# A change to a kernel

A Trainium2 kernel in Tile for eight cores. Each change is traced through the code before it is run; then its result is given, and at the end why.

## The inputs

From the reference program:

~~~python
D_MODEL = 1024
BATCH = 1
SEQ = 512
DEPTH = 2
GRID_W = 64
CHUNK = 128
EPS = 1e-6
MIX_WIDTH = D_MODEL
RET_HEADS = 8
RET_DH = (MIX_WIDTH // 2) // RET_HEADS
RET_WIDTH = RET_HEADS * RET_DH
ROPE_BASE = 10000.0
NA_HEADS = 8
NA_DH = (MIX_WIDTH // 2) // NA_HEADS
NA_WIDTH = NA_HEADS * NA_DH
NA_WIN_R = 8
NA_WIN_C = 16
NA_QBLK = 16
AB_IN_DIM = 4 * RET_WIDTH + 3 * NA_WIDTH
SSD_INNER = 2 * D_MODEL
SSD_HEADDIM = 64
SSD_HEADS = SSD_INNER // SSD_HEADDIM
SSD_GROUPS = 4
SSD_HPG = SSD_HEADS // SSD_GROUPS
SSD_STATE = 128
SSD_CONV = 5
SSD_XBC = SSD_INNER + 2 * SSD_GROUPS * SSD_STATE
SSD_IN_DIM = SSD_INNER + SSD_XBC + 2 * SSD_HEADS
FFN_DIM = 2816
FFN_CONV = 3
N_EVEN = (DEPTH + 1) // 2
N_ODD = DEPTH // 2
kernel_name = 'hybrid_retention_natten_ssd_encoder'
~~~

The reference program's inputs, by name, type and shape, before any split over the cores:

~~~text
x: bfloat16 [1, 512, 1024]
norm_mix_pre: bfloat16 [2, 1024]
norm_mix_post: bfloat16 [2, 1024]
norm_ffn_pre: bfloat16 [2, 1024]
norm_ffn_post: bfloat16 [2, 1024]
ab_w_in: bfloat16 [1, 1024, 3584]
ab_ret_decay_logit: bfloat16 [1, 2, 8]
ab_ret_gn_g: bfloat16 [1, 512]
ab_na_rpb: bfloat16 [1, 8, 15, 31]
ab_w_out: bfloat16 [1, 1024, 1024]
c_w_in: bfloat16 [1, 1024, 5184]
c_conv_w: bfloat16 [1, 5, 3072]
c_conv_b: bfloat16 [1, 3072]
c_dt_bias: bfloat16 [1, 2, 32]
c_a_log: bfloat16 [1, 2, 32]
c_d_skip: bfloat16 [1, 32]
c_norm_g: bfloat16 [1, 2048]
c_w_out: bfloat16 [1, 2048, 1024]
ffn_w_up: bfloat16 [2, 1024, 5632]
ffn_conv_w: bfloat16 [2, 3, 5632]
ffn_conv_b: bfloat16 [2, 5632]
ffn_w_down: bfloat16 [2, 2816, 1024]
~~~

## The kernel

This version passes the check below. Parts that the changes do not touch are left out, as marked.

~~~python
import math
import numpy as np
import ml_dtypes
import concourse.bass as bass
from concourse import mybir
BF = mybir.dt.bfloat16
F32 = mybir.dt.float32
I32 = mybir.dt.int32
AF = mybir.ActivationFunctionType
ALU = mybir.AluOpType
AX = mybir.AxisListType
G = [list(range(8))]
ALL = ("core_a", "core_b", "hbm")
EPS = 1e-6
S = 512
D = 1024
FT = [(0, 128), (128, 128), (256, 96)]
NEG = -1e30
LN8 = math.log(8.0)
def input_shard_spec():
    return {
        "ab_ret_decay_logit": (None, None, ALL),
        "ab_ret_gn_g": (None, ALL),
        "ab_na_rpb": (None, ALL, None, None),
        "c_dt_bias": (None, None, ALL),
        "c_a_log": (None, None, ALL),
        "c_d_skip": (None, ALL),
        "c_norm_g": (None, ALL),
        "c_w_out": (None, ALL, None),
        "ffn_w_down": (None, ALL, None),
    }
# ... lines 32 to 71 left out
def kernel(tc, ins, outs):
# ... lines 73 to 76 left out
    V, A, P, T, SY = nc.vector, nc.scalar, nc.gpsimd, nc.tensor, nc.sync
    cst = {k: nc.inline_tensor(v, name="k_" + k) for k, v in _consts().items()}
    def bc(ap, n):
        return ap.unsqueeze(len(ap.shape)).broadcast_to(list(ap.shape) + [n])
    def hd(ap):
        return ap.rearrange("p (h d) -> p h d", h=4)
    from contextlib import ExitStack
    with ExitStack() as es:
# ... lines 85 to 87 left out
        def sb(shape, dt, name, tag=None, bufs=1):
            if tag is None:
                return pool_[0].tile(shape, dt, name=name)
            return wp.tile(shape, dt, name=name, tag=tag, bufs=bufs)
        def mm(shape=None, dt=F32):
            return pp.tile(shape or [128, 512], dt, name="mm", tag="mm", bufs=5)
        def aux(shape=None, dt=F32):
            return pp.tile(shape or [128, 512], dt, name="aux", tag="aux", bufs=3)
        evn = [0]
        def evac(o, i):
            evn[0] += 1
            if evn[0] % 2:
                A.copy(o, i)
            else:
                V.tensor_copy(o, i)
        def gather(dst, src, stream, pat):
            with tc.collective(replica_groups=G, shared_outs=[dst], sems=1, stream=stream) as cc:
                (rs,) = cc.sems
                inc = cc.remote_dma_broadcast_einops(dst, src, remote_sem=rs, repeat=pat)
                cc.wait_inc(rs, inc, acquire=[dst])
        m0es = ExitStack()
        m0 = m0es.enter_context(tc.sbuf_pool(name="m0", bufs=1))
        def sm0(shape, dt, name):
            return m0.tile(shape, dt, name=name)
# ... lines 112 to 114 left out
        V.memset(epst[:, 1:2], 4 * EPS)
        A.activation(out=actd[:, 0:1], in_=epst[0:1, 0:1], func=AF.Exp)
        zr = sm0([1, 48], BF, "zr")
        V.memset(zr[:], 0.0)
        scr = nc.dram_tensor("rpb_pad", [1, 512], BF)
        P.dma_start(out=scr[:, 0:16], in_=zr[:, 0:16])
        P.dma_start(out=scr[:, 481:512], in_=zr[:, 0:31])
        P.dma_start(out=scr[:, 16:481], in_=ins["ab_na_rpb"][0, :, :, :].rearrange("a b c -> a (b c)"))
        t2 = sm0([16, 15, 48], BF, "t2")
        sa = scr[:, :]
        P.dma_start(out=t2[:], in_=bass.AP(tensor=sa.tensor, offset=sa.offset, ap=[[1, 16], [31, 15], [1, 48]]))
# ... lines 126 to 128 left out
        SY.dma_start(out=pack[:], in_=cst["pack"][:])
        ident = pack[:, 0:128]
        perm = pack[0:64, 128:192]
        x = ins["x"]
# ... lines 133 to 145 left out
        def lw(dst, sec):
            SY.dma_start(out=dst, in_=w_in[0].rearrange("(k p) (s c) -> p k s c", p=128, s=7)[:, :, sec, :][:, :, bass.ds(pid * 64, 64)])
# ... lines 148 to 167 left out
        def load_up(l):
            for kk in range(2):
                for h in range(2):
                    SY.dma_start(out=wu[l][:, 4 * kk:4 * kk + 4, h],
                                 in_=ins["ffn_w_up"][l].rearrange("(k p) c -> p k c", p=128)[:, 4 * kk:4 * kk + 4, bass.ds(pid * 352 + 2816 * h, 352)])
        def load_down(l):
            SY.dma_start(out=wd[l][:, 0:2, :], in_=ins["ffn_w_down"][l, 0:256, :].rearrange("(k p) c -> p k c", p=128))
            SY.dma_start(out=wd[l][0:96, 2, :], in_=ins["ffn_w_down"][l, 256:352, :])
# ... lines 176 to 182 left out
        wz = sb([128, 8, 264], BF, "wz")
        wx = sb([128, 8, 512], BF, "wx")
        SY.dma_start(out=wz[:, :, 0:256], in_=cw[:, :, bass.ds(pid * 256, 256)])
        SY.dma_start(out=wz[:, :, 256:260], in_=cw[:, :, bass.ds(pid * 4 + 5120, 4)])
        SY.dma_start(out=wz[:, :, 260:264], in_=cw[:, :, bass.ds(pid * 4 + 5152, 4)])
        SY.dma_start(out=wx[:, :, 0:256], in_=cw[:, :, bass.ds(pid * 256 + 2048, 256)])
        SY.dma_start(out=wx[:, :, 256:384], in_=cw[:, :, bass.ds(grp * 128 + 4096, 128)])
        SY.dma_start(out=wx[:, :, 384:512], in_=cw[:, :, bass.ds(grp * 128 + 4608, 128)])
        r2 = sb([8, 512], BF, "r2")
        P.memset(r2[:], 0.0)
# ... lines 193 to 208 left out
        load_down(1)
        def rstd_of(o, ss, scale, eps=0):
            A.activation(out=o, in_=ss, func=AF.Sqrt, scale=scale, bias=epst[0:o.shape[0], eps:eps + 1])
            V.reciprocal(o, o)
        junk = sm0([128, 512], BF, "junk")
# ... lines 214 to 219 left out
        V.scalar_tensor_tensor(out=dlf[:, 2:4], in0=dlf[:, 0:2], scalar=-1.0, in1=dlf[:, 0:2], op0=ALU.mult, op1=ALU.min)
        A.activation(out=dlf[:, 2:4], in_=dlf[:, 2:4], func=AF.Exp)
        A.activation(out=dlf[:, 2:4], in_=dlf[:, 2:4], func=AF.Ln, bias=1.0)
        lg = sm0([128, 2], F32, "lg")
        V.scalar_tensor_tensor(out=lg[:], in0=dlf[:, 0:2], scalar=0.0, in1=dlf[:, 2:4], op0=ALU.min, op1=ALU.subtract)
        V.tensor_scalar(out=lg[:, 1:2], in0=lg[:, 1:2], scalar1=-1.0, scalar2=None, op0=ALU.mult)
        A.activation(out=actd[:, 1:2], in_=dlf[0:1, 2:3], func=AF.Sqrt, scale=0.0, bias=1.0)
        ssx = sm0([128, 4], F32, "ssx")
        rx = sm0([128, 4], F32, "rx")
# ... lines 229 to 231 left out
        for t in range(4):
            if t % 2 == 1:
                V.scalar_tensor_tensor(out=sqj[:, 1], in0=xn[:, t], scalar=1.0, in1=xn[:, t], op0=ALU.mult, op1=ALU.mult, accum_out=ssx[:, t:t + 1])
            else:
                A.activation(out=sqj[:, 0], in_=xn[:, t], func=AF.Square, accum_out=ssx[:, t:t + 1])
        for t2_ in range(2):
            rstd_of(rx[:, 2 * t2_:2 * t2_ + 2], ssx[:, 2 * t2_:2 * t2_ + 2], 1.0 / D)
            for t in (2 * t2_, 2 * t2_ + 1):
                V.tensor_scalar(out=hn[:, t], in0=xn[:, t], scalar1=rx[:, t:t + 1], scalar2=None, op0=ALU.mult)
        gt = sb([128, 8, 8], F32, "gt")
        gp = aux([128, 8, 8], BF)
        for k in range(8):
            T.transpose(gp[:, k], r3[:, 128 * k:128 * k + 128], ident[0:8, 0:8])
        V.tensor_copy(gt[:], gp[:])
        for k in range(8):
            tp = mm([128, S], BF)
            for t in range(4):
                T.transpose(tp[:, 128 * t:128 * t + 128], hn[:, t, 128 * k:128 * k + 128], ident)
            if k % 2:
                V.tensor_scalar(out=hT[:, k], in0=tp[:], scalar1=gt[:, k, 0:1], scalar2=None, op0=ALU.mult)
            else:
                A.activation(out=hT[:, k], in_=tp[:], func=AF.Copy, scale=gt[:, k, 0:1])
        dist = sm0([128, 896], F32, "dist")
        P.iota(dist[:], [[1, 896]], base=-384, channel_multiplier=-1, allow_small_or_imprecise_dtypes=True)
# ... lines 256 to 258 left out
        V.tensor_tensor(out=dm1[:, 0], in0=dm1[:, 0], in1=dm1[:, 1], op=ALU.min)
        dmat = sm0([128, 896], F32, "dmat")
        ln8 = sb([128, 1], F32, "ln8")
        P.memset(ln8[:], -LN8)
        A.activation(out=dmat[:], in_=dm1[:, 0], func=AF.Exp, bias=ln8[:])
        nab = sm0([128, 3, 256], BF, "nab")
        for pat, w0 in enumerate((0, -8, -16)):
# ... lines 266 to 280 left out
        for nm, src in (("q", aT), ("k", bT)):
            sw = aux([64, S])
            T.matmul(sw[:], perm, src[0:64, :], start=True, stop=True)
            c1 = sm0([64, S], BF, "rc" + nm)
            V.tensor_tensor(out=c1[:], in0=src[0:64, :], in1=rope[:, 0], op=ALU.mult)
            s1 = sm0([64, S], BF, "rs" + nm)
# ... lines 287 to 296 left out
        for hb in range(2):
            ps = mm([128, 2, 256])
            for i in range(2):
                b = 2 * hb + i
                T.matmul(ps[:, i].rearrange("p (a b) -> p a b", a=8), aT[64:128, 128 * b:128 * b + 128], bv[64:128, :, K0[b]:K0[b] + 32], start=True, stop=False)
                T.matmul(ps[:, i], ident, nab[:, (0, 1, 1, 2)[b]], start=False, stop=True)
            V.tensor_reduce(out=mx[:, 2 * hb:2 * hb + 2], in_=ps[:], axis=AX.X, op=ALU.max)
            V.tensor_scalar(out=mx[:, 2 * hb:2 * hb + 2], in0=mx[:, 2 * hb:2 * hb + 2], scalar1=-0.125, scalar2=None, op0=ALU.mult)
            for i in range(2):
                b = 2 * hb + i
                A.activation(out=pr[:, b], in_=ps[:, i], func=AF.Exp, scale=0.125, bias=mx[:, b:b + 1], accum_out=sm[:, b:b + 1])
        rv = sm0([128, 4, 64], BF, "rv")
        gs = sm0([128, 4, 64], F32, "gs")
# ... lines 310 to 314 left out
        V.tensor_reduce(out=rvm[:], in_=pV[:, :, 0:64], axis=AX.X, op=ALU.add)
        V.tensor_scalar(out=rvm[:], in0=rvm[:], scalar1=1.0 / 64, scalar2=None, op0=ALU.mult)
        V.tensor_tensor(out=rv[:], in0=pV[:, :, 0:64], in1=bc(rvm[:], 64), op=ALU.subtract)
        th = sm0([128, 4, 64], F32, "th")
        A.activation(out=th[:], in_=pV[:, :, 64:128], func=AF.Tanh, scale=0.5)
        V.scalar_tensor_tensor(out=th[:], in0=th[:], scalar=1.0, in1=pV[:, :, 64:128], op0=ALU.add, op1=ALU.mult)
        gh = sm0([128, 64], F32, "gh")
        P.tensor_copy(gh[:], gng[:])
        P.tensor_tensor(out=gs[:], in0=th[:], in1=gh[:].unsqueeze(1).broadcast_to([128, 4, 64]), op=ALU.mult)
# ... lines 324 to 331 left out
        for w in range(8):
            T.transpose(pW[:, w], nvw[:, w // 2, 4 * (w % 2):4 * (w % 2) + 4].rearrange("p a b -> p (a b)"), ident[0:64, 0:64])
        A.copy(vw[:], pW[:])
        yT = sb([128, S], BF, "yT")
# ... lines 336 to 345 left out
        for b in range(4):
            for hf in range(2):
                T.transpose(pTs[:, 2 * b + hf], pr[:, b, 128 * hf:128 * hf + 128], ident)
        prT = sm0([128, 8, 128], BF, "prT")
        A.copy(prT[:], pTs[:])
# ... lines 351 to 356 left out
        for b in range(4):
            A.activation(out=no[:, b], in_=pO[:, b], func=AF.Copy, scale=sm[:, b:b + 1])
        pT = mm([128, S], BF)
        for b in range(4):
            T.transpose(pT[64:128, :].rearrange("p (r c) -> p r c", c=64)[:, :, 16 * b:16 * b + 16], no[:, b], ident)
        A.activation(out=actd[:, 2:3], in_=no[0:1, 3, 0:1], func=AF.Sqrt, scale=0.0, bias=1.0)
        sq = sm0([128, 4, 64], F32, "sq")
        var = sm0([128, 4], F32, "var")
        yc = sm0([128, 4, 64], F32, "yc")
        A.activation(out=sq[:], in_=pY[:], func=AF.Square)
        V.tensor_tensor(out=yc[:], in0=pY[:], in1=gs[:], op=ALU.mult)
        V.tensor_reduce(out=var[:], in_=sq[:], axis=AX.X, op=ALU.add)
        rstd_of(var[:], var[:], 4.0 / 64, 1)
        yr = sm0([128, 4, 64], BF, "yr")
        V.tensor_tensor(out=yr[:], in0=yc[:], in1=bc(var[:], 64), op=ALU.mult)
        A.copy(yT[64:128], pT[64:128])
        pR = mm([64, S], BF)
        for j in range(4):
            T.transpose(pR[:, 128 * j:128 * j + 128], yr[:, j], ident)
        V.tensor_copy(yT[0:64], pR[:])
        xp = aux([128, 8, 66], BF)
        for k in range(8):
            T.transpose(xp[:, k, 0:65], xo[:, 128 * k:128 * k + 128], ident[0:65, 0:65])
        xr = [sb([128, 8, 33], F32, "xrA"), sb([128, 8, 32], F32, "xrB")]
        V.tensor_copy(xr[0][:], xp[:, :, 0:33])
        V.tensor_copy(xr[1][:], xp[:, :, 33:65])
        ones = sb([128, 128], BF, "ones")
        P.memset(ones[:], 1.0)
        ft1 = sb([128, 2, 3, 8], F32, "ft1")
        fp = aux([128, 2, 3, 8], BF)
        for h in range(2):
            for i, (o, n) in enumerate(FT):
                T.transpose(fp[0:n, h, i], r1[:, h, o:o + n], ident[0:8, 0:8])
        for i, (o, n) in enumerate(FT):
            V.tensor_copy(ft1[0:n, :, i], fp[0:n, :, i])
        wuf = [wu[l][:].rearrange("p k a b -> p k (a b)") for l in range(2)]
        for k in range(8):
            P.tensor_scalar(out=wuf[0][:, k], in0=wuf[0][:, k], scalar1=gt[:, k, 4:5], scalar2=1.0, op0=ALU.mult, op1=ALU.mult)
        dg = sb([128, 2, 3, 3, 128], BF, "dg")
        for i, (o, n) in enumerate(FT):
            for tap in range(3):
                P.tensor_scalar(out=dg[0:n, 0, i, tap, 0:n], in0=ident[0:n, 0:n], scalar1=ft1[0:n, 0, i, tap:tap + 1], scalar2=1.0, op0=ALU.mult, op1=ALU.mult)
        m0es.close()
        ones32 = sb([128, 128], F32, "ones32")
        P.memset(ones32[:], 1.0)
        ident32 = sb([128, 128], F32, "ident32")
        P.tensor_copy(ident32[:], ident)
        tri = sb([128, 128], F32, "tri")
        P.memset(tri[:], 1.0)
        P.affine_select(out=tri[:], in_=tri[:], pattern=[[1, 128]], compare_op=ALU.is_ge, fill=0.0, base=0, channel_multiplier=-1)
        smask = sb([128, 2, S], BF, "smask")
        P.memset(smask[:], 0.0)
        P.affine_select(out=smask[:, 0], in_=smask[:, 0], pattern=[[0, 4], [1, 128]], compare_op=ALU.is_ge, fill=NEG, base=0, channel_multiplier=-1)
        P.affine_select(out=smask[:, 1], in_=smask[:, 1], pattern=[[0, 4], [-1, 128]], compare_op=ALU.is_gt, fill=NEG, base=0, channel_multiplier=1)
        ET = mybir.EngineType
        es.enter_context(tc.manual_schedule(engines={ET.PE, ET.Activation, ET.DVE}))
        fill = []
        def filler(n):
            for _ in range(min(n, len(fill))):
                fill.pop(0)()
        def warm(ps, n):
            w_ = min(256, ps.shape[-1])
            for _ in range(n):
                T.matmul(ps[:, 0:w_], ident, wo0[:, 0:w_], start=True, stop=True)
        def act_table(func, dep):
            A.activation(out=actd[:, 3:4], in_=dep, func=func, scale=0.0, bias=1.0)
        def outproj(idx, hf, kparts, khalo=None, pre=None):
            w = 33 if khalo else 32
            src = sb([128, 8, 8, w], BF, f"s{idx}{hf}", f"s{hf}", 1)
            dst = sb([128, 8, 8, w], BF, f"d{idx}{hf}", f"d{hf}", 1)
            for g in range(2):
# ... lines 428 to 435 left out
                def go(q, j, ns):
                    for n in ns:
                        lf, r = kparts[n]
                        T.matmul(pss[q][:, j], lf(4 * g + 2 * q + j), r, start=n == 0, stop=n == last)
                if g == 0 and last:
                    go(0, 0, range(last))
                    go(1, 0, range(last))
                    for q in range(2):
                        go(q, 0, (last,))
                        go(q, 1, range(last + 1))
                else:
                    for q in range(2):
                        for j in range(2):
# ... lines 449 to 459 left out
        class Receive:
            def __init__(self, idx, hf, dw, gpost, final=False, newton=False):
                self.idx, self.hf, self.gpost, self.final, self.newton = idx, hf, gpost, final, newton
                self.dst, self.w = dw
                self.n = f"{idx}{hf}"
            def sums(self, nwarm=0):
                w = self.w
                self.ps = mm([128, 8, w])
                warm(self.ps[:].rearrange("p a b -> p (a b)"), nwarm)
                for r in range(8):
                    T.matmul(self.ps[:].rearrange("p a b -> p (a b)"), ident, self.dst[:, r].rearrange("p a b -> p (a b)"), start=r == 0, stop=r == 7)
                self.sqb = sb([128, 8, w], BF, "sqb" + self.n, "sqb", 2)
                A.activation(out=self.sqb[:], in_=self.ps[:], func=AF.Square)
                self.mg = sb([128, 8, w], F32, "mg" + self.n, "mg", 2)
                V.tensor_tensor(out=self.mg[:], in0=self.ps[:], in1=bc(gt[:, :, self.gpost], w), op=ALU.mult)
            def stat(self, nwarm=0):
                pss = aux([128, 256])
                warm(pss[:], nwarm)
                self.pss = pss[:, 0:self.w]
                for k in range(8):
                    T.matmul(self.pss, ones[:], self.sqb[:, k], start=k == 0, stop=k == 7)
            def newton_steps(self):
# ... lines 482 to 494 left out
                for it in range(2):
# ... lines 496 to 498 left out
                    yield
                    V.scalar_tensor_tensor(out=self.rm[:] if it else y, in0=t[:], scalar=1.5, in1=y, op0=ALU.add, op1=ALU.mult)
                    yield
            def norm(self):
                w, mg = self.w, self.mg
                if not self.newton:
                    self.rm = sb([128, w], F32, "rm" + self.n, "rm", 2)
                    rstd_of(self.rm[:], self.pss, 1.0 / D)
                V.tensor_tensor(out=mg[:], in0=mg[:], in1=self.rm[:].unsqueeze(1).broadcast_to([128, 8, w]), op=ALU.mult)
                xx = xr[self.hf][:, :, 0:w]
                if self.final:
                    V.tensor_tensor(out=xx, in0=xx, in1=mg[:], op=ALU.add)
                    return
                self.h = sb([128, 8, w], BF, "h" + self.n, f"h{self.hf}", 1)
                V.tensor_tensor(out=self.h[:], in0=xx, in1=mg[:], op=ALU.add)
                self.ev = sb([128, 8, 8, w], BF, "e" + self.n, f"e{self.hf}", 1)
                gather(self.ev[:].rearrange("p r d t -> p r (d t)"), self.h[:].rearrange("p d t -> p (d t)"), f"g{self.hf}", "R p f -> S p R f")
                self.sq2 = sb([128, 8, w], BF, "sq2" + self.n, "sq2", 2)
                A.activation(out=self.sq2[:], in_=self.h[:], func=AF.Square)
                V.tensor_tensor(out=xx, in0=xx, in1=mg[:], op=ALU.add)
            def stat2(self, nwarm=0):
                w = self.w
                ps2 = aux([128, 256])
                warm(ps2[:], nwarm)
                ps2 = ps2[:, 0:w]
                for k in range(8):
                    T.matmul(ps2, ones[:], self.sq2[:, k], start=k == 0, stop=k == 7)
                r2_ = self.rs = sb([128, w], F32, "rn" + self.n, "rn", 2)
                rstd_of(r2_[:], ps2, 1.0 / D)
                self.rb = sb([128, 8, w], F32, "rb" + self.n, f"rb{self.hf}", 1)
                gather(self.rb[:], r2_[:], f"rs{self.hf}", "R p t -> S p R t")
        class Ffn:
            def __init__(self, l):
                self.l = l
                self.us = [sb([128, 6, 258], BF, f"us{l}{hf}", f"us{hf}", 1) for hf in range(2)]
                self.act = [sb([128, 3, 256], BF, f"act{l}{hf}", f"act{hf}", 1) for hf in range(2)]
                self.gl = [sb([128, 3, 256], BF, f"gl{l}{hf}", f"gl{hf}", 1) for hf in range(2)]
                P.memset(self.us[0][:, :, 0:1], 0.0)
                P.memset(self.us[1][:, :, 257:258], 0.0)
            def up(self, hf, i, h, r, nwarm=0):
                l, us = self.l, self.us[hf]
                o, n = FT[i]
                ps = mm([128, 8, r.w])
                warm(ps[:].rearrange("p a b -> p (a b)"), nwarm)
                for k in range(8):
                    T.matmul(ps[0:n], wu[l][:, k, h, o:o + n], r.ev[:, :, k, :], start=k == 0, stop=k == 7)
                j = 2 * i + h
                V.tensor_tensor(out=us[0:n, j, 1:257].rearrange("p (r t) -> p r t", r=8), in0=ps[0:n, :, 0:32], in1=r.rb[0:n, :, 0:32], op=ALU.mult)
                if hf == 0:
                    V.tensor_tensor(out=us[0:n, j, 257:258], in0=ps[0:n, 0, 32:33], in1=r.rb[0:n, 0, 32:33], op=ALU.mult)
            def halo(self):
                V.tensor_copy(self.us[1][:, 0:4, 0:1], self.us[0][:, 0:4, 256:257])
                V.tensor_copy(self.us[1][0:96, 4:6, 0:1], self.us[0][0:96, 4:6, 256:257])
            def conv(self, hf, i, h):
                l, us, act, gl = self.l, self.us[hf], self.act[hf], self.gl[hf]
                o, n = FT[i]
                c = 4 * l
                u = us[0:n, 2 * i + h]
                if h == 1:
                    a = act[0:n, i]
                    A.activation(out=a, in_=u[:, 1:257], func=AF.Identity, scale=ft1[0:n, h, i, c + 1:c + 2], bias=ft1[0:n, h, i, c + 3:c + 4])
                    V.scalar_tensor_tensor(out=a, in0=u[:, 0:256], scalar=ft1[0:n, h, i, c:c + 1], in1=a, op0=ALU.mult, op1=ALU.add)
                    V.scalar_tensor_tensor(out=a, in0=u[:, 2:258], scalar=ft1[0:n, h, i, c + 2:c + 3], in1=a, op0=ALU.mult, op1=ALU.add)
                else:
                    pc = mm()
                    for tap in range(3):
                        T.matmul(pc[0:n, 0:256], dg[0:n, l, i, tap, 0:n], u[:, tap:tap + 256], start=tap == 0, stop=tap == 2)
                    A.activation(out=gl[0:n, i], in_=pc[0:n, 0:256], func=AF.Gelu_apprx_tanh, bias=ft1[0:n, h, i, c + 3:c + 4])
                    V.tensor_tensor(out=act[0:n, i], in0=act[0:n, i], in1=gl[0:n, i], op=ALU.mult)
            def parts(self, hf):
                l = self.l
                return [(lambda dt, i=i, n=n: wd[l][0:n, i, 128 * dt:128 * dt + 128], self.act[hf][0:n, i]) for i, (o, n) in enumerate(FT)]
        ORD = [(i, h) for i in range(3) for h in (1, 0)]
        def run_ffn(l, rA, rB, gpost, final, nfill, tail):
            f = Ffn(l)
            f.up(0, *ORD[0], rA, 6)
            rB.stat2()
            act_table(AF.Gelu_apprx_tanh, rB.rs[0:1, 0:1])
            for s in range(1, 6):
                f.up(0, *ORD[s], rA)
                f.conv(0, *ORD[s - 1])
                filler(nfill)
            f.halo()
            f.up(1, *ORD[0], rB)
            f.conv(0, *ORD[5])
            f.up(1, *ORD[1], rB)
            dA = outproj(2 * l + 1, 0, f.parts(0))
            f.conv(1, *ORD[0])
            filler(nfill)
            f.up(1, *ORD[2], rB)
            f.conv(1, *ORD[1])
            filler(nfill)
            f.up(1, *ORD[3], rB)
            f.conv(1, *ORD[2])
            qA = Receive(2 * l + 1, 0, dA, gpost, final, newton=True)
            f.up(1, *ORD[4], rB)
            qA.sums()
            f.conv(1, *ORD[3])
            f.up(1, *ORD[5], rB)
            qA.stat()
            f.conv(1, *ORD[4])
            f.conv(1, *ORD[5])
            for _ in qA.newton_steps():
                pass
            dB = outproj(2 * l + 1, 1, f.parts(1), pre=qA.norm)
            act_table(AF.Sqrt, f.gl[1][0:1, 2, 0:1])
            if not final:
                qA.stat2()
            else:
                tail(0)
            filler(99)
            return qA, Receive(2 * l + 1, 1, dB, gpost, final)
        def mixer_boundary(idx, kpA, khA, kpB, gpost, between=lambda: None, nfill=0):
            dA = outproj(idx, 0, kpA(), khA())
            between()
            dB = outproj(idx, 1, kpB())
            filler(nfill)
            rA, rB = Receive(idx, 0, dA, gpost), Receive(idx, 1, dB, gpost)
            rA.sums(4)
            rA.stat(2)
            rA.norm()
            rB.sums(6)
            rB.stat(2)
            rA.stat2(2)
            rB.norm()
            return rA, rB
        lf0 = lambda dt: wo0[:, 128 * dt:128 * dt + 128]
        ct = sb([128, 4, 8], F32, "ct")
        dgc = sb([128, 4, 5, 128], BF, "dgc")
        spf = sb([128, 3, 8], F32, "spf")
        def f_ct():
            cp = aux([128, 4, 8], BF)
            for i in range(4):
                T.transpose(cp[:, i], r2[:, 128 * i:128 * i + 128], ident[0:8, 0:8])
            V.tensor_copy(ct[:], cp[:])
            V.tensor_copy(spf[:, 0:2], sp[:, 0:2])
            V.tensor_scalar(out=spf[:, 2, 0:4], in0=sp[:, 2, 0:4], scalar1=0.5, scalar2=None, op0=ALU.mult)
        fill.append(f_ct)
        for k in range(8):
            def f_wx(k=k):
                V.tensor_scalar(out=wx[:, k], in0=wx[:, k], scalar1=gt[:, k, 1:2], scalar2=None, op0=ALU.mult)
            def f_wz(k=k):
                V.tensor_scalar(out=wz[:, k], in0=wz[:, k], scalar1=gt[:, k, 1:2], scalar2=None, op0=ALU.mult)
            def f_dg(k=k):
                for m in (2 * k, 2 * k + 1) if k < 6 else (k + 6,):
                    i, tap = divmod(m, 5)
                    A.activation(out=dgc[:, i, tap], in_=ident, func=AF.Copy, scale=ct[:, i, tap:tap + 1])
            def f_dg2(k=k):
                if k >= 2:
                    i, tap = divmod(k + 12, 5)
                    A.activation(out=dgc[:, i, tap], in_=ident, func=AF.Copy, scale=ct[:, i, tap:tap + 1])
            fill += [f_wx, f_dg, f_wz, f_dg2] if k >= 2 else [f_wx, f_dg, f_wz]
        for k in range(2):
            fill.append(lambda k=k: V.tensor_scalar(out=wo1[:, k], in0=wo1[:, k], scalar1=ct[:, k, 6:7], scalar2=None, op0=ALU.mult))
        rA, rB = mixer_boundary(0, lambda: [(lf0, yT[:, 0:256])], lambda: [(lf0, yT[:, 256:257])], lambda: [(lf0, yT[:, 256:512])], 2, nfill=7)
        qA, qB = run_ffn(0, rA, rB, 6, False, 5, None)
        m1es = ExitStack()
        pool_[0] = m1es.enter_context(tc.sbuf_pool(name="m1", bufs=1, reuse_waits="tile"))
        nA = sb([128, 8], F32, "nA")
        rn = sb([128, 4], F32, "rnn")
        rh_ = sb([128, 4], F32, "rnh")
        zs = sb([128, 4, 256], BF, "zs")
        zt = sb([128, 4, 256], F32, "zt")
        dtr = sb([128, 4, 8], F32, "dtr")
        us = sb([128, 4, S + 4], BF, "usd")
        evk = sb([128, 8, S], BF, "evk")
        hl = sb([128, 4, 8, 16], BF, "hl")
        P.memset(hl[:, :, 3:8], 0.0)
        P.memset(us[:, :, 0:2], 0.0)
        P.memset(us[:, :, S + 2:S + 4], 0.0)
        def in_x(hf, i, q, mid=None, nwarm=0):
            ps = mm([128, 8, 32])
            warm(ps[:].rearrange("p a b -> p (a b)"), nwarm)
            for k in range(8):
                if mid and k == 4:
                    mid()
                T.matmul(ps[:], wx[:, k, 128 * i:128 * i + 128], q.ev[:, :, k, :], start=k == 0, stop=k == 7)
            V.tensor_tensor(out=us[:, i, 2 + 256 * hf:258 + 256 * hf], in0=ps[:].rearrange("p a b -> p (a b)"), in1=q.rb[:].rearrange("p a b -> p (a b)"), op=ALU.mult)
        def in_zcopy(hf, q):
            V.tensor_copy(evk[:, :, 256 * hf:256 * hf + 256].rearrange("p d (r t) -> p r d t", r=8), q.ev[:])
        def in_rn(hf, q):
            prn = aux([128, 2])
            for t in range(2):
                T.matmul(prn[:, t:t + 1], q.rb[0:1].rearrange("p a b -> p (a b)")[:, 128 * t:128 * t + 128], ones32[0:1, 0:1], start=True, stop=True)
            V.tensor_copy(rn[:, 2 * hf:2 * hf + 2], prn[:])
            V.tensor_scalar(out=rh_[:, 2 * hf:2 * hf + 2], in0=prn[:], scalar1=0.5, scalar2=None, op0=ALU.mult)
        def in_z(t):
            ps = in_zmm(t)
            in_zdt(t, ps)
            return ps
        def in_zmm(t):
            ps = mm()
            for k in range(8):
                T.matmul(ps[:, 0:264], evk[:, k, 128 * t:128 * t + 128], wz[:, k], start=k == 0, stop=k == 7)
            return ps
        def in_zdt(t, ps):
            V.scalar_tensor_tensor(out=dtr[:, t], in0=ps[:, 256:264], scalar=rn[:, t:t + 1], in1=spf[:, 0], op0=ALU.mult, op1=ALU.add)
        def in_zs(t, ps):
            A.activation(out=zt[:, t], in_=ps[:, 0:256], func=AF.Tanh, scale=rh_[:, t:t + 1])
            V.scalar_tensor_tensor(out=zs[:, t], in0=zt[:, t], scalar=1.0, in1=ps[:, 0:256], op0=ALU.add, op1=ALU.mult)
        def wu1(k):
            V.tensor_scalar(out=wuf[1][:, k], in0=wuf[1][:, k], scalar1=gt[:, k, 5:6], scalar2=None, op0=ALU.mult)
        def dg1(m):
            i, tap = divmod(m, 3)
            n = FT[i][1]
            A.activation(out=dg[0:n, 1, i, tap, 0:n], in_=ident[0:n, 0:n], func=AF.Copy, scale=ft1[0:n, 0, i, 4 + tap:5 + tap])
        dt_ = sb([128, 4, 8], F32, "dt_")
        ld = sb([128, 4, 8], F32, "ld")
        la = sb([128, 4, 8], F32, "la")
        in_x(0, 2, qA, nwarm=6)
        in_zcopy(0, qA)
        in_x(0, 3, qA)
        wu1(0)
        qB.sums(2)
        dg1(0)
        dg1(1)
        in_x(0, 0, qA, qB.stat)
        qB.norm()
        in_rn(0, qA)
        pz = [in_z(0)]
        in_x(0, 1, qA)
        qB.stat2()
        act_table(AF.Exp, qB.rs[0:1, 0:1])
        pz.append(in_z(1))
        A.activation(out=nA[:], in_=spf[:, 1], func=AF.Exp)
        in_zcopy(1, qB)
        in_x(1, 2, qB)
        for t in range(2):
            in_zs(t, pz[t])
        ps2 = in_zmm(2)
        in_rn(1, qB)
        in_zdt(2, ps2)
        ps3 = in_z(3)
        V.scalar_tensor_tensor(out=dt_[:], in0=dtr[:], scalar=-1.0, in1=dtr[:], op0=ALU.mult, op1=ALU.min)
        A.activation(out=dt_[:], in_=dt_[:], func=AF.Exp)
        A.activation(out=dt_[:], in_=dt_[:], func=AF.Ln, bias=1.0)
        V.tensor_copy(xr[0][:, :, 32], qB.ev[:, 0, :, 0])
        in_x(1, 3, qB)
        wu1(1)
        V.scalar_tensor_tensor(out=dt_[:], in0=dtr[:], scalar=0.0, in1=dt_[:], op0=ALU.max, op1=ALU.add)
        V.tensor_scalar(out=ld[:], in0=dt_[:], scalar1=1e-35, scalar2=None, op0=ALU.max)
        V.scalar_tensor_tensor(out=la[:], in0=dt_[:], scalar=-1.0, in1=nA[:].unsqueeze(1).broadcast_to([128, 4, 8]), op0=ALU.mult, op1=ALU.mult)
        A.activation(out=ld[:], in_=ld[:], func=AF.Ln)
        act_table(AF.Exp, ld[0:1, 0, 0:1])
        in_zs(2, ps2)
        in_zs(3, ps3)
        in_x(1, 0, qB)
        pcs = aux([128, 2, 4, 8])
        T.matmul(pcs[:, 0].rearrange("p a b -> p (a b)"), tri[:], la[:].rearrange("p a b -> p (a b)"), start=True, stop=True)
        T.matmul(pcs[:, 1].rearrange("p a b -> p (a b)"), ones32[:], la[:].rearrange("p a b -> p (a b)"), start=True, stop=True)
        in_x(1, 1, qB)
        rc = sb([128, 4, 16], F32, "rc")
        V.tensor_copy(rc[:, :, 0:4], pcs[:, 0, :, 0:4])
        V.tensor_tensor(out=rc[:, :, 4:8], in0=la[:, :, 4:8], in1=pcs[:, 0, :, 4:8], op=ALU.subtract)
        V.tensor_tensor(out=rc[:, :, 8:16], in0=ld[:], in1=rc[:, :, 0:8], op=ALU.subtract)
        bT_ = sb([128, S], BF, "bTs")
        cT_ = sb([128, S], BF, "cTs")
        bct = sb([128, 2, S], F32, "bct")
        xs = sb([128, 4, 256], BF, "xs")
        xt = sb([128, 4, 256], F32, "xt")
        def conv_bc(i, o):
            ps = mm()
            for tap in range(5):
                T.matmul(ps[:], dgc[:, i, tap], us[:, i, tap:tap + S], start=tap == 0, stop=False)
            T.matmul(ps[:], r2[:, 128 * i:128 * i + 128], sel5[:], start=False, stop=True)
            A.activation(out=bct[:, i - 2], in_=ps[:], func=AF.Tanh, scale=0.5)
            V.scalar_tensor_tensor(out=o[:], in0=bct[:, i - 2], scalar=1.0, in1=ps[:], op0=ALU.add, op1=ALU.mult)
        def conv_x(t):
            ps = mm([128, 256])
            T.matmul(ps[:], sel5[:, 0:128], r2[:, 0:256], start=True, stop=False)
            for i in range(2):
                for tap in range(5):
                    T.matmul(ps[:, 128 * i:128 * i + 128], us[:, i, 128 * t + tap:128 * t + tap + 128], dgc[:, i, tap], start=False, stop=i == 1 and tap == 4)
            A.activation(out=xt[:, t], in_=ps[:], func=AF.Tanh, scale=0.5)
            V.scalar_tensor_tensor(out=xs[:, t], in0=xt[:, t], scalar=1.0, in1=ps[:], op0=ALU.add, op1=ALU.mult)
        r1_ = sb([128, 4, 16], F32, "r1_")
        V.tensor_copy(hl[:, :, 0], rc[:])
        V.tensor_tensor(out=r1_[:], in0=rc[:], in1=hl[:, :, 0], op=ALU.subtract)
        V.tensor_copy(hl[:, :, 1], r1_[:])
        V.tensor_tensor(out=hl[:, :, 2], in0=r1_[:], in1=hl[:, :, 1], op=ALU.subtract)
        conv_bc(2, bT_)
        prr = aux([128, S], BF)
        for t in range(4):
            T.transpose(prr[:, 128 * t:128 * t + 128], hl[:, t].rearrange("p a b -> p (a b)"), ident)
        rr = sb([128, S], BF, "rr")
        V.tensor_copy(rr[:], prr[:])
        conv_bc(3, cT_)
        for k in (2, 3, 4):
            wu1(k)
        ex = sb([128, 20, 4], F32, "ex")
        V.tensor_tensor(out=ex[:, 0:3], in0=pcs[:, 1, 0:3, 0:4], in1=rc[:, 0:3, 8:12], op=ALU.add)
        V.tensor_tensor(out=ex[:, 3:5], in0=pcs[:, 1, 1:3, 0:4], in1=ex[:, 0:2], op=ALU.add)
        V.tensor_tensor(out=ex[:, 5], in0=pcs[:, 1, 2, 0:4], in1=ex[:, 3], op=ALU.add)
        V.tensor_copy(ex[:, 6:9], rc[:, 1:4, 12:16])
        V.tensor_tensor(out=ex[:, 9:11], in0=pcs[:, 1, 1:3, 4:8], in1=ex[:, 7:9], op=ALU.add)
        V.tensor_tensor(out=ex[:, 11], in0=pcs[:, 1, 1, 4:8], in1=ex[:, 10], op=ALU.add)
        V.tensor_copy(ex[:, 12:16], rc[:, :, 0:4])
        V.tensor_tensor(out=ex[:, 16:20], in0=pcs[:, 1, :, 4:8], in1=rc[:, :, 4:8], op=ALU.add)
        A.activation(out=ex[:, 0:12], in_=ex[:, 0:12], func=AF.Exp)
        A.activation(out=ex[:, 12:20], in_=ex[:, 12:20], func=AF.Exp, bias=ln8[:])
        conv_x(0)
        conv_x(1)
        wf = sb([128, 8, S], BF, "wf")
        gg = sb([128, 8, S], BF, "gg")
        qks = sb([128, S], BF, "qks")
        bn = sb([128, 4, 128], BF, "bn")
        def decay(r):
            pg = mm()
            T.matmul(pg[:], ssel[:, r], rr[:], start=True, stop=False)
            T.matmul(pg[:], ident, smask[:, 0 if r < 4 else 1], start=False, stop=False)
            for t in range(4):
                T.matmul(pg[:, 128 * t:128 * t + 128], rr[:, 128 * t:128 * t + 128], ssel[:, 8 + r], start=False, stop=t == 3)
            A.activation(out=gg[:, r], in_=pg[:], func=AF.Exp)
        def weigh(r):
            V.tensor_tensor(out=wf[:, r], in0=gg[:, r], in1=qks[:], op=ALU.mult)
        SRC = (0, 1, 2, 0, 1, 0, 1, 2, 3, 2, 3, 3)
        vs = sb([128, 12, 256], BF, "vs")
        vk = sb([128, 4, 256], BF, "vk")
        def vscale(n, e):
            e.tensor_tensor(out=hd(vs[:, n]), in0=hd(xs[:, SRC[n]]), in1=bc(ex[:, n], 64), op=ALU.mult)
        def vskip(t):
            P.tensor_tensor(out=hd(vk[:, t]), in0=hd(xs[:, t]), in1=bc(spf[:, 2, 0:4], 64), op=ALU.mult)
        FP = {1: (0,), 2: (3, 1), 3: (5, 4, 2)}
        BP = {2: (8,), 1: (7, 10), 0: (6, 9, 11)}
        hs = sb([128, 2, 4, 256], BF, "hs")
        yi = sb([128, 2, 4, 256], BF, "yi")
        def state(d, c):
            lst = (FP, BP)[d][c]
            p_ = aux([128, 256])
            for q, n in enumerate(lst):
                T.matmul(p_[:], bn[:, SRC[n]], vs[:, n], start=q == 0, stop=q == len(lst) - 1)
            A.copy(hs[:, d, c], p_[:])
        def y_inter(d, t):
            pi = aux([128, 256])
            T.matmul(pi[:], cT_[:, 128 * t:128 * t + 128], hs[:, d, t], start=True, stop=True)
            V.tensor_tensor(out=hd(yi[:, d, t]), in0=hd(pi[:]), in1=bc(ex[:, 12 + 4 * d + t], 64), op=ALU.mult)
        pq = mm()
        for t in range(4):
            T.matmul(pq[:, 128 * t:128 * t + 128], bT_[:, 128 * t:128 * t + 128], cT_[:, 128 * t:128 * t + 128], start=True, stop=True)
        A.activation(out=qks[:], in_=pq[:], func=AF.Copy, scale=0.125)
        decay(0)
        vskip(0)
        vscale(0, V)
        vscale(3, V)
        pbn = mm([128, 4, 128], BF)
        for t in range(4):
            T.transpose(pbn[:, t], bT_[:, 128 * t:128 * t + 128], ident)
        A.copy(bn[:], pbn[:])
        weigh(0)
        vscale(5, P)
        vskip(1)
        vscale(1, V)
        conv_x(2)
        decay(1)
        weigh(1)
        vscale(6, P)
        vscale(4, V)
        conv_x(3)
        decay(2)
        state(0, 1)
        weigh(2)
        vscale(2, V)
        vskip(2)
        vscale(9, P)
        decay(3)
        state(0, 2)
        weigh(3)
        vscale(8, V)
        vskip(3)
        vscale(11, P)
        y_inter(0, 1)
        vscale(7, V)
        vscale(10, V)
        decay(4)
        state(0, 3)
        weigh(4)
        y_inter(0, 2)
        decay(5)
        state(1, 2)
        state(1, 1)
        weigh(5)
        y_inter(0, 3)
        state(1, 0)
        decay(6)
        weigh(6)
        y_inter(1, 2)
        y_inter(1, 1)
        decay(7)
        act_table(AF.Sqrt, gg[0:1, 7, 0:1])
        y_inter(1, 0)
        weigh(7)
        for k in range(5, 8):
            wu1(k)
        for k in range(2, 9):
            dg1(k)
        ys = sb([128, 4, 256], F32, "ys")
        ysq = sb([128, 2, 256], BF, "ysq")
        ssy = [sb([128, 3], F32, "ssyA"), sb([128, 1], F32, "ssyB")]
        sse = [sb([128, 8, 3], F32, "sseA"), sb([128, 8, 1], F32, "sseB")]
        yT2 = wp.tile([128, 2, S], BF, name="yT2")
        DIRS = [(1,), (0, 1), (0, 1), (0,)]
        def y_intra(t):
            tt = slice(128 * t, 128 * t + 128)
            py = mm([128, 256])
            T.matmul(py[:], ident, vk[:, t], start=True, stop=False)
            for h in range(4):
                hh = slice(64 * h, 64 * h + 64)
                T.matmul(py[:, hh], wf[:, h, tt], xs[:, t, hh], start=False, stop=False)
                T.matmul(py[:, hh], wf[:, 4 + h, tt], xs[:, t, hh], start=False, stop=False)
            for d in DIRS[t]:
                T.matmul(py[:], ident, yi[:, d, t], start=False, stop=d == DIRS[t][-1])
            V.scalar_tensor_tensor(out=ys[:, t], in0=py[:], scalar=rn[:, t:t + 1], in1=zs[:, t], op0=ALU.mult, op1=ALU.mult)
            o = ssy[t // 3][:, t % 3:t % 3 + 1]
            A.activation(out=ysq[:, t % 2], in_=ys[:, t], func=AF.Square, accum_out=o)
        def y_exchange(hf):
            gather(sse[hf][:], ssy[hf][:], f"n{hf}", "R p f -> S p R f")
        def y_scale(hf, ts):
            n = len(ts)
            ssp = sb([128, 2, n], F32, f"ssp{hf}")
            V.tensor_copy(ssp[:], sse[hf][:, bass.ds(grp * 2, 2), :])
            rg_ = sb([128, n], F32, f"rg{hf}")
            V.tensor_tensor(out=rg_[:], in0=ssp[:, 0], in1=ssp[:, 1], op=ALU.add)
            rstd_of(rg_[:], rg_[:], 1.0 / 512, 1)
            yn = sb([128, n, 256], BF, f"yn{hf}")
            for q, t in enumerate(ts):
                V.tensor_scalar(out=yn[:, q], in0=ys[:, t], scalar1=rg_[:, q:q + 1], scalar2=None, op0=ALU.mult)
            return yn
        def y_turn(ts, yn):
            n = len(ts)
            for c in range(2):
                tp = mm([128, n, 128], BF)
                for q in range(n):
                    T.transpose(tp[:, q], yn[:, q, 128 * c:128 * c + 128], ident)
                evac(yT2[:, c, 128 * ts[0]:128 * ts[-1] + 128], tp[:].rearrange("p q t -> p (q t)"))
        for t in range(3):
# ... lines 934 to 942 left out
        lf1 = [(lambda dt, c=c: wo1[:, c, 128 * dt:128 * dt + 128]) for c in range(2)]
        rA, rB = mixer_boundary(2, lambda: [(lf1[c], yT2[:, c, 0:256]) for c in range(2)],
                                lambda: [(lf1[c], yT2[:, c, 256:257]) for c in range(2)],
                                lambda: [(lf1[c], yT2[:, c, 256:512]) for c in range(2)], 3,
# ... lines 947 to 950 left out
        def finish(hf):
            fo = m2.tile([32, D], BF, name=f"fo{hf}")
            for q in range(2):
                ps = mm([32, 4, 128])
                for d in range(4):
                    T.transpose(ps[:, d], xr[hf][:, 4 * q + d, 0:32], ident32[:])
                evac(fo[:, 512 * q:512 * q + 512], ps[:].rearrange("p a b -> p (a b)"))
            fe = m2.tile([32, 8, D], BF, name=f"fe{hf}")
            gather(fe[:], fo[:], f"o{hf}", "R p f -> S p R f")
            SY.dma_start(out=out[0, 256 * hf:256 * hf + 256].rearrange("(r p) d -> p r d", p=32), in_=fe[:])
        qA, qB = run_ffn(1, rA, rB, 7, True, 0, finish)
        qB.sums()
        qB.stat()
        qB.norm()
        finish(1)
~~~

## The check

Each version is built for the chip and then run in the instruction-level simulator with its race detector on. The run must end, and the outputs must be finite and agree with the reference within bounds. A version can fail by a data race, a semaphore race, a deadlock, NaN or inf, wrong values, a read of memory that it has not written, or a refusal by the build. The simulator fills memory that was never written with NaN and refuses most reads of bytes that still belong to an earlier tile. Tile gives a tile its slot at its first write; tiles of one tag take their slots in the order in which the code first writes them, while other ready work may be reordered; a deadlock over slots is found when the kernel is built.

## Change 1, to the kernel above

~~~diff
--- before.py
+++ after.py
@@ -635,8 +635,6 @@
             V.tensor_scalar(out=spf[:, 2, 0:4], in0=sp[:, 2, 0:4], scalar1=0.5, scalar2=None, op0=ALU.mult)
         fill.append(f_ct)
         for k in range(8):
-            def f_wx(k=k):
-                V.tensor_scalar(out=wx[:, k], in0=wx[:, k], scalar1=gt[:, k, 1:2], scalar2=None, op0=ALU.mult)
             def f_wz(k=k):
                 V.tensor_scalar(out=wz[:, k], in0=wz[:, k], scalar1=gt[:, k, 1:2], scalar2=None, op0=ALU.mult)
             def f_dg(k=k):
@@ -647,11 +645,19 @@
                 if k >= 2:
                     i, tap = divmod(k + 12, 5)
                     A.activation(out=dgc[:, i, tap], in_=ident, func=AF.Copy, scale=ct[:, i, tap:tap + 1])
-            fill += [f_wx, f_dg, f_wz, f_dg2] if k >= 2 else [f_wx, f_dg, f_wz]
+            fill += [f_dg, f_wz, f_dg2] if k >= 2 else [f_dg, f_wz]
         for k in range(2):
             fill.append(lambda k=k: V.tensor_scalar(out=wo1[:, k], in0=wo1[:, k], scalar1=ct[:, k, 6:7], scalar2=None, op0=ALU.mult))
         rA, rB = mixer_boundary(0, lambda: [(lf0, yT[:, 0:256])], lambda: [(lf0, yT[:, 256:257])], lambda: [(lf0, yT[:, 256:512])], 2, nfill=7)
-        qA, qB = run_ffn(0, rA, rB, 6, False, 5, None)
+        for k in range(8):
+            P.tensor_scalar(out=wx[:, k], in0=wx[:, k], scalar1=gt[:, k, 1:2], scalar2=1.0, op0=ALU.mult, op1=ALU.mult)
+        for k in range(8):
+            P.tensor_scalar(out=wuf[1][:, k], in0=wuf[1][:, k], scalar1=gt[:, k, 5:6], scalar2=1.0, op0=ALU.mult, op1=ALU.mult)
+        def dg1(m):
+            i, tap = divmod(m, 3)
+            n = FT[i][1]
+            A.activation(out=dg[0:n, 1, i, tap, 0:n], in_=ident[0:n, 0:n], func=AF.Copy, scale=ft1[0:n, 0, i, 4 + tap:5 + tap])
+        qA, qB = run_ffn(0, rA, rB, 6, False, 4, None)
         m1es = ExitStack()
         pool_[0] = m1es.enter_context(tc.sbuf_pool(name="m1", bufs=1, reuse_waits="tile"))
         nA = sb([128, 8], F32, "nA")
@@ -696,26 +702,22 @@
         def in_zs(t, ps):
             A.activation(out=zt[:, t], in_=ps[:, 0:256], func=AF.Tanh, scale=rh_[:, t:t + 1])
             V.scalar_tensor_tensor(out=zs[:, t], in0=zt[:, t], scalar=1.0, in1=ps[:, 0:256], op0=ALU.add, op1=ALU.mult)
-        def wu1(k):
-            V.tensor_scalar(out=wuf[1][:, k], in0=wuf[1][:, k], scalar1=gt[:, k, 5:6], scalar2=None, op0=ALU.mult)
-        def dg1(m):
-            i, tap = divmod(m, 3)
-            n = FT[i][1]
-            A.activation(out=dg[0:n, 1, i, tap, 0:n], in_=ident[0:n, 0:n], func=AF.Copy, scale=ft1[0:n, 0, i, 4 + tap:5 + tap])
         dt_ = sb([128, 4, 8], F32, "dt_")
         ld = sb([128, 4, 8], F32, "ld")
         la = sb([128, 4, 8], F32, "la")
         in_x(0, 2, qA, nwarm=6)
         in_zcopy(0, qA)
         in_x(0, 3, qA)
-        wu1(0)
-        qB.sums(2)
         dg1(0)
         dg1(1)
+        qB.sums(2)
+        dg1(2)
         in_x(0, 0, qA, qB.stat)
         qB.norm()
         in_rn(0, qA)
         pz = [in_z(0)]
+        for m in range(3, 7):
+            dg1(m)
         in_x(0, 1, qA)
         qB.stat2()
         act_table(AF.Exp, qB.rs[0:1, 0:1])
@@ -732,25 +734,27 @@
         V.scalar_tensor_tensor(out=dt_[:], in0=dtr[:], scalar=-1.0, in1=dtr[:], op0=ALU.mult, op1=ALU.min)
         A.activation(out=dt_[:], in_=dt_[:], func=AF.Exp)
         A.activation(out=dt_[:], in_=dt_[:], func=AF.Ln, bias=1.0)
+        in_x(1, 3, qB)
         V.tensor_copy(xr[0][:, :, 32], qB.ev[:, 0, :, 0])
-        in_x(1, 3, qB)
-        wu1(1)
         V.scalar_tensor_tensor(out=dt_[:], in0=dtr[:], scalar=0.0, in1=dt_[:], op0=ALU.max, op1=ALU.add)
         V.tensor_scalar(out=ld[:], in0=dt_[:], scalar1=1e-35, scalar2=None, op0=ALU.max)
         V.scalar_tensor_tensor(out=la[:], in0=dt_[:], scalar=-1.0, in1=nA[:].unsqueeze(1).broadcast_to([128, 4, 8]), op0=ALU.mult, op1=ALU.mult)
         A.activation(out=ld[:], in_=ld[:], func=AF.Ln)
         act_table(AF.Exp, ld[0:1, 0, 0:1])
-        in_zs(2, ps2)
-        in_zs(3, ps3)
         in_x(1, 0, qB)
         pcs = aux([128, 2, 4, 8])
         T.matmul(pcs[:, 0].rearrange("p a b -> p (a b)"), tri[:], la[:].rearrange("p a b -> p (a b)"), start=True, stop=True)
         T.matmul(pcs[:, 1].rearrange("p a b -> p (a b)"), ones32[:], la[:].rearrange("p a b -> p (a b)"), start=True, stop=True)
-        in_x(1, 1, qB)
         rc = sb([128, 4, 16], F32, "rc")
+        r1_ = sb([128, 4, 16], F32, "r1_")
         V.tensor_copy(rc[:, :, 0:4], pcs[:, 0, :, 0:4])
         V.tensor_tensor(out=rc[:, :, 4:8], in0=la[:, :, 4:8], in1=pcs[:, 0, :, 4:8], op=ALU.subtract)
         V.tensor_tensor(out=rc[:, :, 8:16], in0=ld[:], in1=rc[:, :, 0:8], op=ALU.subtract)
+        V.tensor_copy(hl[:, :, 0], rc[:])
+        V.tensor_tensor(out=r1_[:], in0=rc[:], in1=hl[:, :, 0], op=ALU.subtract)
+        in_x(1, 1, qB)
+        V.tensor_copy(hl[:, :, 1], r1_[:])
+        V.tensor_tensor(out=hl[:, :, 2], in0=r1_[:], in1=hl[:, :, 1], op=ALU.subtract)
         bT_ = sb([128, S], BF, "bTs")
         cT_ = sb([128, S], BF, "cTs")
         bct = sb([128, 2, S], F32, "bct")
@@ -771,11 +775,6 @@
                     T.matmul(ps[:, 128 * i:128 * i + 128], us[:, i, 128 * t + tap:128 * t + tap + 128], dgc[:, i, tap], start=False, stop=i == 1 and tap == 4)
             A.activation(out=xt[:, t], in_=ps[:], func=AF.Tanh, scale=0.5)
             V.scalar_tensor_tensor(out=xs[:, t], in0=xt[:, t], scalar=1.0, in1=ps[:], op0=ALU.add, op1=ALU.mult)
-        r1_ = sb([128, 4, 16], F32, "r1_")
-        V.tensor_copy(hl[:, :, 0], rc[:])
-        V.tensor_tensor(out=r1_[:], in0=rc[:], in1=hl[:, :, 0], op=ALU.subtract)
-        V.tensor_copy(hl[:, :, 1], r1_[:])
-        V.tensor_tensor(out=hl[:, :, 2], in0=r1_[:], in1=hl[:, :, 1], op=ALU.subtract)
         conv_bc(2, bT_)
         prr = aux([128, S], BF)
         for t in range(4):
@@ -783,8 +782,10 @@
         rr = sb([128, S], BF, "rr")
         V.tensor_copy(rr[:], prr[:])
         conv_bc(3, cT_)
-        for k in (2, 3, 4):
-            wu1(k)
+        in_zs(2, ps2)
+        in_zs(3, ps3)
+        conv_x(0)
+        conv_x(1)
         ex = sb([128, 20, 4], F32, "ex")
         V.tensor_tensor(out=ex[:, 0:3], in0=pcs[:, 1, 0:3, 0:4], in1=rc[:, 0:3, 8:12], op=ALU.add)
         V.tensor_tensor(out=ex[:, 3:5], in0=pcs[:, 1, 1:3, 0:4], in1=ex[:, 0:2], op=ALU.add)
@@ -794,10 +795,6 @@
         V.tensor_tensor(out=ex[:, 11], in0=pcs[:, 1, 1, 4:8], in1=ex[:, 10], op=ALU.add)
         V.tensor_copy(ex[:, 12:16], rc[:, :, 0:4])
         V.tensor_tensor(out=ex[:, 16:20], in0=pcs[:, 1, :, 4:8], in1=rc[:, :, 4:8], op=ALU.add)
-        A.activation(out=ex[:, 0:12], in_=ex[:, 0:12], func=AF.Exp)
-        A.activation(out=ex[:, 12:20], in_=ex[:, 12:20], func=AF.Exp, bias=ln8[:])
-        conv_x(0)
-        conv_x(1)
         wf = sb([128, 8, S], BF, "wf")
         gg = sb([128, 8, S], BF, "gg")
         qks = sb([128, S], BF, "qks")
@@ -838,6 +835,8 @@
         A.activation(out=qks[:], in_=pq[:], func=AF.Copy, scale=0.125)
         decay(0)
         vskip(0)
+        A.activation(out=ex[:, 0:12], in_=ex[:, 0:12], func=AF.Exp)
+        A.activation(out=ex[:, 12:20], in_=ex[:, 12:20], func=AF.Exp, bias=ln8[:])
         vscale(0, V)
         vscale(3, V)
         pbn = mm([128, 4, 128], BF)
@@ -887,10 +886,6 @@
         act_table(AF.Sqrt, gg[0:1, 7, 0:1])
         y_inter(1, 0)
         weigh(7)
-        for k in range(5, 8):
-            wu1(k)
-        for k in range(2, 9):
-            dg1(k)
         ys = sb([128, 4, 256], F32, "ys")
         ysq = sb([128, 2, 256], BF, "ysq")
         ssy = [sb([128, 3], F32, "ssyA"), sb([128, 1], F32, "ssyB")]
~~~

### Trace

1. The hunks, in order.
 - Filler block: `f_wx` is deleted, and `fill` gets `[f_dg, f_wz, f_dg2]` or `[f_dg, f_wz]`.
 - Before `run_ffn(0, ...)`: GpSimd scales `wx` (eight slices by `gt[:, k, 1:2]`) and `wuf[1]` (eight slices by `gt[:, k, 5:6]`). `dg1` is defined here, and nfill goes from 5 to 4.
 - Odd-layer start: the later definitions of `wu1` and `dg1` are deleted, as is `wu1(0)`. Calls `dg1(0)`, `dg1(1)`, `dg1(2)` stand around `qB.sums(2)`, and `for m in range(3, 7): dg1(m)` follows `in_z(0)`.
 - Middle: the copy into `xr[0][:, :, 32]` follows `in_x(1, 3, qB)`. `wu1(1)` goes. `in_zs(2, ps2)` and `in_zs(3, ps3)` leave their place. The `r1_`/`hl` block moves up around `in_x(1, 1, qB)`.
 - After `conv_bc(3, cT_)`: `wu1` of 2, 3, 4 goes. The two `in_zs` calls and `conv_x(0)`, `conv_x(1)` come in.
 - The two Exp activations on `ex` move behind `decay(0)` and `vskip(0)`.
 - Before `ys`: `wu1` of 5 to 7 and `for k in range(2, 9): dg1(k)` are deleted.

2. Filler count: does every filler still run before its product is used? The new list has 1 (`f_ct`) + 2·2 + 6·3 + 2 = 25 entries. The mixer pops 7: `f_ct`, dg0, wz0, dg1, wz1, then k = 2's dg and wz. The s loop of `run_ffn` pops 4 at each of five trips, so 7 + 16 = 23 after s = 4 and the last two at s = 5. `filler` takes `min(n, len(fill))`, so nothing overruns. `f_ct` still comes first, before any read of `ct`. The `dgc` diagonals are m = 0..11 from k < 6, 12 and 13 from k = 6 and 7, and 14..19 from `f_dg2`: all twenty. `wz` and `wo1` are complete.

3. GpSimd scaling: are the operands legal, and is every slice written? `wx` is SBUF bf16 and `gt` is SBUF fp32 with `[128, 1]` slices; no PSUM is touched, which the Trainium skill's PSUM page forbids to GpSimd. The form `scalar2=1.0, op0=ALU.mult, op1=ALU.mult` is that used for `wuf[0]`. All of k = 0..7 are covered for both tensors. Each output slice equals its input slice, with no cross-partition read, and the two sets of bytes are disjoint, so one Q7 core reads only partitions it owns. `in_x` reads `wx` on TensorE after these writes in the code, and Tile orders that from the tracked access. The old `wu1` calls 0, 1, 2-4 and 5-7 amount to the same eight slices, so no slice of `wuf[1]` is lost or scaled twice.

4. `in_zs(2)` and `in_zs(3)` now come after five more `mm` tiles. Can the five slots deadlock? Held are `ps2` and `ps3`. Between them and their readers come `in_x(1,3)`, `in_x(1,0)`, `in_x(1,1)`, `conv_bc(2)` and `conv_bc(3)`. The first three take the remaining three slots. `conv_bc(2)` then needs one, and the DVE reads of the `in_x` tiles stand earlier in the DVE order and depend on nothing later. If Tile takes any free slot, `in_x(1,3)`'s slot serves. If slots were taken strictly in turn, `conv_bc(2)` would want `ps2`'s slot while `in_zs(2)` sits behind `conv_bc(3)`'s Tanh on ScalarE: a cycle. Tile's scheduler allocates from a free pool, so the first reading applies; some residual doubt stays.

5. `hl` block: `rc` is complete (columns 0:4, 4:8, 8:16) before `V.tensor_copy(hl[:, :, 0], rc[:])`. `r1_` is created before its first write. `hl[:, :, 1]` and `hl[:, :, 2]` are written before the transposes into `prr`. `in_x(1, 1, qB)` between them touches only `us`, one `mm` tile and `q.rb`.

6. Exp on `ex` moved: does any reader see the unexponentiated values? The additions within `ex` (slots 3:6, 9:12) are all before it. The first multiplicative readers are `vscale(0, V)` and `vscale(3, V)`, right after the new place; `vskip(0)` reads only `spf` and `xs`. `y_inter` reads 13..18 later still. Values unchanged.

7. `xr[0][:, :, 32]` copy: it reads `qB.ev`, gathered in `qB.norm()` long before. `in_x(1, 3, qB)` does not touch `xr`. Harmless swap.

8. `dg` for layer 1: are all nine diagonals still written? `i, tap = divmod(m, 3)` with i in 0..2 and tap in 0..2 needs m = 0..8.
 - Before: `dg1(0)`, `dg1(1)`, then `range(2, 9)`, which is 2..8. Nine in all.
 - After: `dg1(0)`, `dg1(1)`, `dg1(2)`, then `range(3, 7)`, which is 3, 4, 5, 6. Seven in all.
 - Missing are m = 7, giving (2, 1), and m = 8, giving (2, 2): `dg[0:96, 1, 2, 1, 0:96]` and `dg[0:96, 1, 2, 2, 0:96]`.

9. Can another writer fill those bytes? `dg = sb([128, 2, 3, 3, 128], BF, "dg")` has no memset in the printed code. The GpSimd loop after it writes `dg[0:n, 0, i, tap, 0:n]`, index 0 only. `f_dg` and `f_dg2` write `dgc`, another tile. `fill` holds no `dg1`. The omitted lines around the `y_` calls and the second `mixer_boundary` are not changed by the diff; the earlier printed calls already made all nine, so a second writer there has no printed sign.

10. Are they read? `run_ffn(1, ...)` builds `Ffn(1)`. At s = 1..4, `conv(0, *ORD[s - 1])` handles i = 0 and i = 1; the h = 0 cases use m = 0..5, all written. After `f.halo()`, `f.conv(0, *ORD[5])` has ORD[5] = (2, 0), so o = 256 and n = 96. The loop `T.matmul(pc[0:n, 0:256], dg[0:n, l, i, tap, 0:n], ...)` reads tap 0 (m = 6, written), then tap 1 (m = 7, never written) as the stationary operand. Tap 2 is the same, and half 1 repeats it in `f.conv(1, *ORD[5])`. No branch skips this.

11. Weighing: the slot question of step 4 is only possible under another allocator, while the missing diagonals are certain on every schedule. The two 96-column blocks of `dg` have no printed writer, and TensorE reads them. The NaN fill would carry on through Gelu into `act` and the output, but the read itself comes first. The forecast is a failure by a read of memory never written.

Verdict before the run: it reads memory that it has not written, or goes out of bounds (chance of passing: 4 in 100).

### Result

The version read memory that it had not written, or went out of bounds.

~~~text
concourse.bass_interp.WorkerFailure: Worker process crashed during simulation: 1 (exit code 1), 2 (exit code 1), 3 (exit code 1), 4 (exit code 1), 5 (exit code 1), 6 (exit code 1), 7 (exit code 1), 8 (exit code 1)
Worker 1 raised RuntimeError: Attempt to read data for sbuf tensor dg_605 (id: 78) accessed memory that's uninitialized
(The other workers' errors are in this exception's `raised`, and on stderr.)
~~~

## Trying a fix

Steps 8 to 10 of the trace found this fault. The message's `dg_605` is the tile `dg`, whose layer 1 diagonals m = 7 and m = 8 the change stopped writing; all eight workers crashed, and worker 1's error names that tile. A repair must supply both calls before `run_ffn(1, ...)` while keeping them early, as the change does. The loop after `in_z(0)` is the place.

~~~diff
--- before.py
+++ after.py
@@ -717,5 +717,5 @@
         in_rn(0, qA)
         pz = [in_z(0)]
-        for m in range(3, 7):
+        for m in range(3, 9):
             dg1(m)
         in_x(0, 1, qA)
~~~

With `range(3, 9)` the calls are m = 0 to 8, so all nine layer 1 diagonals are written before `run_ffn(1, ...)`. The two added activations read `ident` and `ft1`, both written long before, and take no tile or PSUM slot. What remains is a second fault that the first hid: the `mm` slots held by `ps2` and `ps3` past `conv_bc(3, cT_)`. The build got past that allocation, so a deadlock there is unlikely. Chance of passing: 91 in 100.

The patched version passed the check.

The pass confirms that the two missing calls were the fault, and that the later `in_zs(2, ps2)` and `in_zs(3, ps3)` leave no deadlock over `mm` slots, so the second fault that the try names was only a risk and is not there; the patched version was not run on a chip. The patch cures the fault: it adds two writes and no other order, and gives up no part of the change. The moved blocks were not run one by one, so none is proven alone.

## Why change 1 failed

The deciding rule is that for most reads, this matmul's included, bytes may not be read before they are written; it comes from the check and the message. Before the change, `for k in range(2, 9)` after `weigh(7)` supplied the last seven diagonals, ahead of `run_ffn(1, ...)`.

A chip would be harmed too: by the code, two of the three taps of the last 96 channels' gate convolution would use whatever SBUF held. That was not run.

The trace in hindsight. Step 8 decided it, and steps 9 and 10 followed the two missing diagonals to their reader. Step 9 leaned on left-out lines for the absence of another writer, which the message bears out. Step 5 is inexact where it says that `in_x(1, 1, qB)` touches only `us`, one `mm` tile and `q.rb`: it also reads `wx` and `q.ev`. The `hl` block uses neither, so its conclusion stands. Step 4 left a doubt about `mm` slots: the failing version reached simulation, so the build found no deadlock, and the patched version keeps the same order of `in_zs(2, ps2)` and the two `conv_bc` calls.

To carry over. When calls that fill the parts of one tile are moved and split over several loops, list the indices each call covers and compare the union with the indices its readers use, including the last one.
